# A change to a kernel

A Trainium2 kernel in raw Bass. Each change is traced through the code before it is run; then its result is given, and at the end why.

## The inputs

From the reference program:

~~~python
D_MODEL = 1024
BATCH = 1
SEQ = 256
DEPTH = 2
DEC_BATCH = 8
DEC_SEQ = 8
PAST_LEN = 2048
PAGE_SIZE = 128
N_MIXERS = 2
N_LAYERS_A = (DEPTH + 1) // 2
N_LAYERS_B = DEPTH // 2
A_HEADS = 8
A_KEY = 128
A_VAL = D_MODEL // A_HEADS
B_HEADS = 4
B_KEY = D_MODEL // 2 // B_HEADS
B_VAL = D_MODEL // B_HEADS
B_GATE_RANK = 16
B_GATE_NORMALIZER = 16.0
CHUNK = 16
MEM_LEN = 256
X_HEADS = 4
X_HEAD_DIM = D_MODEL // X_HEADS
N_EXPERTS = 16
N_GROUPS = 4
EXPERTS_PER_GROUP = N_EXPERTS // N_GROUPS
TOP_K = 2
D_EXPERT = 512
DN_ALPHA = (2 * DEPTH) ** 0.25
DN_BETA = (8 * DEPTH) ** -0.25
LN_EPS = 1e-5
RMS_EPS = 1e-6
A_IN = 2 * A_HEADS * A_KEY + A_HEADS * A_VAL + D_MODEL
B_IN = 2 * B_HEADS * B_KEY + B_HEADS * B_VAL + D_MODEL + B_GATE_RANK
kernel_name = "hgrn2_gla_memxattn_grouped_moe_step"
F32 = jnp.float32
_drawn_inputs = setup_inputs
def setup_inputs(seed: int = 0) -> dict:
    key = jax.random.key(seed)
    ks = iter(jax.random.split(key, 32))
    def nrm(shape, scale):
        return jax.random.normal(next(ks), shape, F32) * scale
    D = D_MODEL
    return {
        "x_prompt": nrm((BATCH, SEQ, D), 1.0),
        "x_sample": nrm((DEC_BATCH, DEC_SEQ, D), 1.0),
        "state_hgrn": nrm((N_LAYERS_A, DEC_BATCH, A_HEADS, A_KEY, A_VAL), 0.5),
        "state_gla": nrm((N_LAYERS_B, DEC_BATCH, B_HEADS, B_KEY, B_VAL), 1.0),
        "cache_mem_k": nrm((DEPTH, DEC_BATCH, MEM_LEN, X_HEADS, X_HEAD_DIM), 1.0),
        "cache_mem_v": nrm((DEPTH, DEC_BATCH, MEM_LEN, X_HEADS, X_HEAD_DIM), 1.0),
        "mem_prompt": nrm((BATCH, MEM_LEN, D), 1.0),
        "hgrn_w_in": nrm((N_LAYERS_A, D, A_IN), D ** -0.5),
        "hgrn_lb_logits": nrm((DEPTH + 1, A_HEADS * A_KEY), 0.1),
        "hgrn_norm_g": 1.0 + nrm((N_LAYERS_A, A_VAL), 0.02),
        "hgrn_w_out": nrm((N_LAYERS_A, A_HEADS * A_VAL, D), DN_BETA * (A_HEADS * A_VAL) ** -0.5),
        "gla_w_in": nrm((N_LAYERS_B, D, B_IN), D ** -0.5),
        "gla_w_gk2": nrm((N_LAYERS_B, B_GATE_RANK, B_HEADS * B_KEY), B_GATE_RANK ** -0.5),
        "gla_b_gk2": nrm((N_LAYERS_B, B_HEADS * B_KEY), 0.02),
        "gla_norm_g": 1.0 + nrm((N_LAYERS_B, B_VAL), 0.02),
        "gla_w_out": nrm((N_LAYERS_B, B_HEADS * B_VAL, D), DN_BETA * (B_HEADS * B_VAL) ** -0.5),
        "xattn_w_q": nrm((DEPTH, D, D), D ** -0.5),
        "xattn_w_kv": nrm((DEPTH, D, 2 * D), D ** -0.5),
        "xattn_w_o": nrm((DEPTH, D, D), DN_BETA * D ** -0.5),
        "router_w": nrm((D, N_EXPERTS), D ** -0.5),
        "router_bias": nrm((N_EXPERTS,), 0.01),
        "moe_w_gate": nrm((DEPTH, N_EXPERTS, D, D_EXPERT), D ** -0.5),
        "moe_w_up": nrm((DEPTH, N_EXPERTS, D, D_EXPERT), D ** -0.5),
        "moe_w_down": nrm((DEPTH, N_EXPERTS, D_EXPERT, D), DN_BETA * D_EXPERT ** -0.5),
        "ln_g": 1.0 + nrm((DEPTH, 3, D), 0.02),
        "ln_b": nrm((DEPTH, 3, D), 0.02),
    }
def setup_inputs(seed=0):
    import zlib
    import numpy as np
    out = dict(_drawn_inputs(seed))
    spreads = {}
    factors = {'hgrn_norm_g': 3.232, 'gla_b_gk2': 6.455, 'gla_norm_g': 8.0}
    for name, (base, spread) in spreads.items():
        noise = np.random.default_rng([zlib.crc32(name.encode()), seed]).standard_normal(out[name].shape)
        drawn = base * np.exp(spread * noise) if base else spread * noise
        out[name] = __import__('jax').numpy.asarray(drawn.astype(out[name].dtype))
    for name, factor in factors.items():
        out[name] = (out[name] * factor).astype(out[name].dtype)
    return out
~~~

## The kernel

This version passes the check below. Parts that the changes do not touch are left out, as marked.

~~~python
from contextlib import ExitStack
import concourse.bass as bass
from concourse import mybir
F32 = mybir.dt.float32
F32R = mybir.dt.float32r
I32 = mybir.dt.int32
U32 = mybir.dt.uint32
ACT = mybir.ActivationFunctionType
ALU = mybir.AluOpType
AX_X = mybir.AxisListType.X
P = 128
D = 1024
KT = D // P
# ... lines 14 to 17 left out
TILES = 3
# ... lines 19 to 22 left out
EXPERTS, GROUPS, EPG = 16, 4, 4
# ... lines 24 to 29 left out
NB = 512
# ... lines 31 to 43 left out
MR, MH = 8, 4
# ... lines 45 to 101 left out
def side_order(first, last):
    out = [(1 if first else -1, "cw", 0)]
    for j, (what, n) in sorted(SIDE.items()):
        if (what == "s" and first) or (what in "gt" and last):
            continue
        out.append((j, what, n))
# ... lines 108 to 117 stand in the diff
    with ExitStack() as ctx:
        def sb(name, shape, dt=F32):
            return ctx.enter_context(nc.sbuf_tensor(name, shape, dt))
        def sem(name):
            return ctx.enter_context(nc.semaphore(name))
        with nc.sbuf_tensor("raw", [P, NR, 4, NB], F32) as raw:
            pass
        w_lo = sb("w_lo", [P, NR, 4, NB], F32R)
        with nc.sbuf_tensor("hi_raw", [P, NH, 4, NB], F32) as hi_raw:
            pass
        w_hi = sb("w_hi", [P, NH, 4, NB], F32R)
        x = sb("x", [P, TILES, D])
        xt_hi = sb("xt_hi", [P, KT, TILES * P], F32R)
        xt_lo = sb("xt_lo", [P, KT, TILES * P], F32R)
        ln_gb = sb("ln_gb", [P, 2, D])
        ident = sb("ident", [P, P])
# ... lines 134 to 136 left out
        before = sb("before", [P, P])
# ... lines 138 to 154 left out
        r_hi = sb("r_hi", [P, KT, EXPERTS], F32R)
        r_lo = sb("r_lo", [P, KT, EXPERTS], F32R)
# ... lines 157 to 160 left out
        mean_var = sb("mean_var", [P, TILES, 2])
        rstd = sb("rstd", [P, TILES])
# ... lines 163 to 165 left out
        ps = ctx.enter_context(nc.psum_tensor("ps", [P, 8, 512], F32))
# ... lines 167 to 173 left out
        for l in range(LAYERS):
            H, V, VB, _ = mixer_shape(l)
# ... lines 176 to 205 left out
        st_moe = stage("moe", {
# ... lines 207 to 209 left out
            "y_hi": ([P, D], F32R), "y_lo": ([P, D], F32R),
# ... lines 211 to 213 left out
            "sc": ([P, TILES, EXPERTS], F32), "sel": ([P, TILES, EXPERTS], F32),
            "pair": ([P, TILES, GROUPS, 6], F32), "gs": ([P, TILES, GROUPS], F32),
            "gm": ([P, TILES], F32), "g": ([P, TILES, GROUPS], F32),
            "r1": ([P, TILES, EXPERTS], F32), "r2": ([P, TILES, EXPERTS], F32), "r3": ([P, TILES, EXPERTS], F32),
            "m1": ([P, TILES], F32), "pos": ([P, TILES, GROUPS], F32), "p2": ([P, TILES, GROUPS], F32),
            "mc": ([P, 1], F32), "mc2": ([P, 1], F32)})
        loaded = [sem(f"w_loaded{i}") for i in range(MR)]
        w_high = sem("w_high")
        w_low = sem("w_low")
        w_used = sem("w_used")
        evac = [sem("evac0"), sem("evac1")]
        xt_ps, xt_h, xt_l, xt_pad = sem("xt_ps"), sem("xt_h"), sem("xt_l"), sem("xt_pad")
        v_high = sem("v_high")
        consts_in, consts = sem("consts_in"), sem("consts")
        ident_made = sem("ident_made")
# ... lines 229 to 235 stand in the diff
        mx_sig, mx_fg, mx_ln, mx_scan = sem("mx_sig"), sem("mx_fg"), sem("mx_ln"), sem("mx_scan")
        mx_lr, mx_lrc, mx_z, mx_min = sem("mx_lr"), sem("mx_lrc"), sem("mx_z"), sem("mx_min")
        hd_t, hd_e, hd_tab, hd_kp, hd_qp = sem("hd_t"), sem("hd_e"), sem("hd_tab"), sem("hd_kp"), sem("hd_qp")
        hd_lev, hd_carry, hd_sc, hd_tr = sem("hd_lev"), sem("hd_carry"), sem("hd_sc"), sem("hd_tr")
        hd_sel, hd_kt, hd_u, hd_mid, hd_end = sem("hd_sel"), sem("hd_kt"), sem("hd_u"), sem("hd_mid"), sem("hd_end")
        hd_kh, hd_kl, hd_km, hd_vh, hd_vl = sem("hd_kh"), sem("hd_kl"), sem("hd_km"), sem("hd_vh"), sem("hd_vl")
        hd_in, hd_os, hd_sa = sem("hd_in"), sem("hd_os"), sem("hd_sa")
        hd_o, hd_us, hd_ss = sem("hd_o"), sem("hd_us"), sem("hd_ss")
        hd_sq, hd_og, hd_ms, hd_ln, hd_r = sem("hd_sq"), sem("hd_og"), sem("hd_ms"), sem("hd_ln"), sem("hd_r")
        hd_y, hd_hi, hd_fin = sem("hd_y"), sem("hd_hi"), sem("hd_fin")
        s0_in = [sem("s0_in0"), sem("s0_in1"), sem("s0_in2")]
        s0_out = [sem("s0_out0"), sem("s0_out1"), sem("s0_out2")]
        s_out = [sem("s_out0"), sem("s_out1")]
        at_z = sem("at_z")
        at_v = [sem(f"at_v{i}") for i in range(7)]
        at_tr, at_ka, at_kv = sem("at_tr"), sem("at_ka"), sem("at_kv")
        at_sc, at_max, at_exp, at_p = sem("at_sc"), sem("at_max"), sem("at_exp"), sem("at_p")
        at_vs, at_pt, at_pta, at_ptv, at_pv = sem("at_vs"), sem("at_pt"), sem("at_pta"), sem("at_ptv"), sem("at_pv")
        at_ona, at_onv, at_ot, at_oh, at_ol = sem("at_ona"), sem("at_onv"), sem("at_ot"), sem("at_oh"), sem("at_ol")
        rt_w, rt_c, rt_ps, rt_e, rt_g, rt_pos, rt_n, rt_comb = sem("rt_w"), sem("rt_c"), sem("rt_ps"), sem("rt_e"), sem("rt_g"), sem("rt_pos"), sem("rt_n"), sem("rt_comb")
        mo = [{k: sem(f"mo{l}_{k}") for k in (
# ... lines 257 to 295 left out
        def _(sp):
            def load(k, groups, src, dst=None):
# ... lines 298 to 305 left out
                sp.dma_start(raw[:, slot_of(k)] if dst is None else dst, src).then_inc(loaded[slot_of(k)], 16)
# ... lines 307 to 314 left out
            def dense(first, last, groups):
                for k in range(first, last):
                    l = 0 if k < CHUNKS0 else 1
                    n = k - keys_no(l)
                    if 0 <= n < KV_CHUNKS:
                        kind, n = ("k", n) if n < BATCHES else ("v", n - BATCHES + NH)
                        load(k, groups, memory(l, kind, n), raw[:, slot_of(k)].rearrange("p (t u) c -> p t u c", u=2))
                        if (kind, n) == ("k", 3):
                            values(l, 0)
                        elif (kind, n) == ("k", BATCHES - 1):
                            values(l, 1)
                            values(l, 2)
                        elif (kind, n) == ("v", 4):
                            sp.wait_ge(at_sc, 3 * l + 2)
                            values(l, 5)
                    else:
                        k2 = k - l * KV_CHUNKS - (KV_CHUNKS if n >= KV_CHUNKS else 0)
                        w, col = block_source(k2 // 2)
                        load(k, groups, chunk_of(w, col, k2 % 2))
                        if n == KV_CHUNKS + 1:
                            sp.wait_ge(at_sc, 3 * l + 3)
                            for n in range(6, BATCHES):
                                values(l, n)
# ... lines 338 to 363 left out
            for l in range(LAYERS):
                H, V, VB, _ = mixer_shape(l)
# ... lines 366 to 411 left out
        def _(pool):
            steps = [0]
            def link(ins):
                steps[0] += 1
                ins.then_inc(pool_step, 1)
                pool.wait_ge(pool_step, steps[0])
# ... lines 418 to 472 left out
            def load_ln(q):
                if q:
                    pool.wait_ge(ln_done, TILES * q)
                pool.dma_start(ln_gb[:, 0, :], a["ln_g"][q // 3, q % 3].partition_broadcast(P)).then_inc(ln_in, 16)
                pool.dma_start(ln_gb[:, 1, :], a["ln_b"][q // 3, q % 3].partition_broadcast(P)).then_inc(ln_in, 16)
# ... lines 478 to 548 left out
            for l in range(LAYERS):
                H, V, VB, _ = mixer_shape(l)
# ... lines 551 to 577 left out
        def _(act):
            splits = [0]
            def split(k, groups):
# ... lines 581 to 591 left out
                nc.scalar.activation(hi_at(hi_slot(k)), raw_at(r), ACT.Copy).then_inc(w_high, 1)
            def split_expert(l, j, g, first):
# ... lines 594 to 596 left out
                nc.scalar.activation(hi_at(j % MH), raw_at(j % MR), ACT.Copy).then_inc(w_high, 1)
            def split_next(n, g):
# ... lines 599 to 601 left out
                nc.scalar.activation(hi_at(hi_slot(k)), raw_at(slot_of(k)), ACT.Copy).then_inc(w_high, 1)
# ... lines 603 to 608 left out
                act.wait_ge(w_used, at(chunk_no(db) + 2, groups, GCH))
                return nc.scalar.activation(out, ins, func, **kw)
            def transposed(u, tiles):
                for kt in range(KT):
# ... lines 613 to 622 stand in the diff
                act.wait_ge(mo[l]["read"], added)
                rows, aside = x[0:n, t, :], st_moe["h"][0:n].rearrange("p e f -> p (e f)")
                nc.scalar.activation(aside, rows, ACT.Copy, scale=-1.0 / D, accum_out=mean_var[0:n, t, 0:1]).then_inc(ln_mean, 1)
                act.wait_ge(ln_mean, TILES * l + t + 1)
                nc.scalar.activation(aside, rows, ACT.Square, bias=mean_var[0:n, t, 0:1], accum_out=mean_var[0:n, t, 1:2]).then_inc(ln_var, 1)
                act.wait_ge(ln_var, TILES * q + t + 1)
                rs = rstd[0:n, t:t + 1]
                nc.scalar.activation(rs, mean_var[0:n, t, 1:2], ACT.Ln, bias=ln_eps[0:n, 0:1], scale=1.0 / D).then_inc(act_step, 1)
                act.wait_ge(act_step, TILES * q + t + 1)
                nc.scalar.activation(rs, rs, ACT.Exp, scale=-0.5).then_inc(ln_rstd, 1)
            def turned(u, t):
                n = live(t)
                per = NB // n
# ... lines 636 to 659 stand in the diff
                act.wait_ge(hd_t, c + 1 if l == 0 else 3)
                hs = slice(4 * c, 4 * c + 4)
                e, b = m["e"], m["b"][:, hs, :]
                nc.scalar.activation(e[:, 1, hs, :], e[:, 0, hs, :], ACT.Exp, scale=-gs)
# ... lines 664 to 668 left out
            def head_keys(l, h):
                m, n = st_mix[l], l * 8 + h
                act.wait_ge(hd_tr, n + 1)
                nc.scalar.activation(m["kt"][:, n % 2], ps[:, 2, 0:PROMPT], ACT.Copy).then_inc(hd_kt, 1)
                if h:
                    act.wait_ge(hd_km, n)
                nc.scalar.activation(high_low_keys(l)[0:96], ps[0:96, 2, PROMPT:2 * PROMPT].rearrange("p (f k) -> p f k", f=2), ACT.Copy).then_inc(hd_kh, 1)
            def head_rows(l, h):
                V, m, n = mixer_shape(l)[1], st_mix[l], l * 8 + h
                act.wait_ge(hd_in, n + 1)
                nc.scalar.activation(m["os"][:, 0], ps[:, 5, 0:2 * V], ACT.Copy).then_inc(hd_os, 1)
            def head_mid(l, h):
# ... lines 681 to 684 left out
                nc.scalar.activation(m["st"][:, n % 2, 0:V], ps[:, 3, 0:V], ACT.Copy).then_inc(hd_mid, 1)
# ... lines 686 to 693 left out
            def head_norm(l, h):
# ... lines 695 to 703 left out
                nc.scalar.activation(xt_hi[:, h * VB:(h + 1) * VB, 0:NT], m["y"][:], ACT.Copy).then_inc(hd_hi, 1)
# ... lines 705 to 707 left out
            for db in range(KV_BLOCKS):
# ... lines 709 to 711 left out
                block_out(db, None, st_kv["out"][:, par], ps[:, 4 * par:4 * par + 2, :], ACT.Copy).then_inc(evac[par], 1)
# ... lines 713 to 715 left out
            nc.scalar.activation(r_hi[:], router[:], ACT.Copy).then_inc(rt_w, 1)
# ... lines 717 to 719 left out
            for l in range(LAYERS):
# ... lines 721 to 725 left out
                def decay_args():
                    act.wait_ge(mx_lr, 1)
                    nc.scalar.activation(m["lr_t"], ps[0:16, 7, 0:NT], ACT.Copy).then_inc(mx_lrc, 1)
# ... lines 729 to 736 left out
                for nb in range(IN_BLOCKS[l]):
# ... lines 738 to 747 left out
                    elif kind == "v":
# ... lines 749 to 755 left out
                        nc.scalar.activation(m["v"][64:P, 2, c * NB:(c + 1) * NB], ps[0:64, 4 * par + 2, :], ACT.Copy).then_inc(v_high, 1)
# ... lines 757 to 787 left out
                for c in range(2):
# ... lines 789 to 791 left out
                    nc.scalar.activation(t_["qs"][:, 4 * c:4 * c + 4, :, 0:8], ps[:, b4:b4 + 4, PROMPT:NT].rearrange("p c (b i) -> p c b i", b=8),
                                         ACT.Copy).then_inc(evac[d2 % 2], 1)
                def keys_out(n):
                    for s in (0, 2):
# ... lines 796 to 798 left out
                        nc.scalar.activation(t_["kt"][:, n % KT_SLOTS, 2 * s:2 * s + 2, :], ps[:, key_bank(n, s), :].rearrange("p (b m) -> p b m", b=2),
                                             ACT.Copy).then_inc(at_ka, 1)
# ... lines 801 to 808 left out
                def prompt_pt(r):
                    act.wait_ge(at_pt, 8 * l + r + 1)
                    nc.scalar.activation(t_["pt"][:, r % 2, :, (r // 2) * P:(r // 2 + 1) * P],
                                         ps[:, (0, 1, 6, 7)[r], :].rearrange("p (h q) -> p h q", h=XH), ACT.Copy).then_inc(at_pta, 1)
                def samples_pt(r):
                    act.wait_ge(at_pt, 8 * l + 4 + 2 * r + 1)
                    nc.scalar.activation(t_["pts"][:, r, 0], ps[:, 6 - 2 * r, :].rearrange("p (h s) -> p h s", h=XH), ACT.Copy).then_inc(at_pta, 1)
                def rows_out(r):
# ... lines 817 to 820 left out
                    nc.scalar.activation(t_["rows"][:, r, 0:NB], ps[:, 6 - 2 * r, :], ACT.Copy).then_inc(at_ona, 1)
                def rows_back(r):
                    act.wait_ge(at_ot, 2 * l + r + 1)
                    nc.scalar.activation(xt_hi[:, :, PROMPT + 32 * r:PROMPT + 32 * r + 32].rearrange("p k (b i) -> p k b i", b=4),
                                         ps[:, 2 - 2 * r:4 - 2 * r, :].rearrange("p a (k b i) -> p (a k) b i", k=4, b=4)[:, :, :, 0:8],
                                         ACT.Copy).then_inc(at_oh, 1)
# ... lines 827 to 840 left out
                for c in range(2):
                    act.wait_ge(at_pv, 2 * l + c + 1)
                    nc.scalar.activation(xt_hi[:, 4 * c:4 * c + 4, 0:PROMPT], ps[:, 2 - 2 * c:4 - 2 * c, :].rearrange("p a (b q) -> p (a b) q", b=2),
                                         ACT.Copy).then_inc(at_oh, 1)
# ... lines 845 to 856 left out
                layer_norm(3 * l + 1, 3 + 3 * l, True)
                m, s = st_moe, mo[l]
                g0 = 0 if groups is None else groups
# ... lines 860 to 866 stand in the diff
                    split_expert(l, j, g0, True)
                def side(i, what, n, k, bank_no=7):
                    if what == "s":
# ... lines 870 to 872 left out
                    if what == "cw":
                        nc.scalar.activation(m["cw"][:], bank[:, 0:EPG], ACT.Copy).then_inc(s["read"], 1)
                    elif what == "pt":
                        nc.scalar.activation(m["pick_t"][:], bank[:, 0:TILES * P], ACT.Copy).then_inc(s["read"], 1)
                    elif what == "g":
                        nc.scalar.activation(m["xg"][:, n * NB:(n + 1) * NB], bank, ACT.Copy).then_inc(s["read"], 1)
                    else:
                        nc.scalar.activation(xt_hi[:, 4 * n:4 * n + 4, 0:P], bank.rearrange("p (k s) -> p k s", k=4), ACT.Copy).then_inc(s["xgh"], 1)
                def sums_out(g):
                    act.wait_ge(w_used, at(base, g, GCH))
                    nc.scalar.activation(m["y_hi"][:].rearrange("p (a c) -> p a c", a=2), ps[:, 4:6, :], ACT.Copy).then_inc(s["yh"], 1)
                def visit(i, first, last_one):
                    g = i if groups is None else groups + i
# ... lines 886 to 888 left out
                    for j in range(GCH):
# ... lines 890 to 894 left out
                        if j in T_AFTER:
                            e = T_AFTER[j]
                            act.wait_ge(s["t"], i * EPG + e + 1)
                            nc.scalar.activation(m["ht_hi"][:, e % 2], ps[:, 6, :].rearrange("p (k s) -> p k s", k=4), ACT.Copy).then_inc(s["hth"], 1)
# ... lines 899 to 901 left out
                        if first and 4 <= j < 4 + TILES:
                            act.wait_ge(s["xl"], TILES)
                            nc.scalar.activation(x[:, j - 4, :], x[:, j - 4, :], ACT.Copy, scale=ALPHA).then_inc(s["scaled"], 1)
# ... lines 905 to 931 left out
        def _(dve):
            splits, steps = [0], [0]
            def link(ins):
                steps[0] += 1
                ins.then_inc(dve_step, 1)
                dve.wait_ge(dve_step, steps[0])
            def split(k, groups):
                dve.wait_ge(w_high, at(k + 1, groups, GCH))
                nc.vector.tensor_tensor(lo_at(slot_of(k)), raw_at(slot_of(k)), hi_at(hi_slot(k)).bitcast(F32), ALU.subtract).then_inc(w_low, 1)
            def split_expert(k, j, g):
                dve.wait_ge(w_high, at(k + 1, g, GCH))
                nc.vector.tensor_tensor(lo_at(j % MR), raw_at(j % MR), hi_at(j % MH).bitcast(F32), ALU.subtract).then_inc(w_low, 1)
            def split_next(n, g):
                k = CHUNKS0 + n
                dve.wait_ge(w_high, at(k + GCH + 1, g, GCH))
                nc.vector.tensor_tensor(lo_at(slot_of(k)), raw_at(slot_of(k)), hi_at(hi_slot(k)).bitcast(F32), ALU.subtract).then_inc(w_low, 1)
# ... lines 948 to 954 left out
            def transposed(u, tiles):
                for kt in range(KT):
                    dve.wait_ge(xt_h, 8 * u + kt + 1)
                    nc.vector.tensor_tensor(xt_lo[:, kt, 0:tiles * P], ps[:, kt % 4, 0:tiles * P],
                                            xt_hi[:, kt, 0:tiles * P].bitcast(F32), ALU.subtract).then_inc(xt_l, 1)
# ... lines 960 to 968 left out
            def samples_pad(src):
                nc.vector.tensor_copy(xt_hi[:, :, NT:TILES * P], src).then_inc(xt_pad, 1)
            def tile_stats(t, c):
                n = live(t)
                return nc.vector.bn_stats(stats[0:n, t, 6 * c:6 * c + 6], x[0:n, t, c * NB:(c + 1) * NB])
# ... lines 974 to 983 left out
                link(ins)
            def tile_norm(q, t):
                n = live(t)
# ... lines 987 to 998 stand in the diff
                dve.wait_ge(ln_mean, TILES * l + t + 1)
                if t:
                    dve.wait_ge(ln_done, TILES * q + t)
                aside = st_moe["xg"][0:n, :]
                link(nc.vector.scalar_tensor_tensor(out=aside, in0=x[0:n, t, :], scalar=mean_var[0:n, t, 0:1], in1=ln_gb[0:n, 0, :],
                                                    op0=ALU.add, op1=ALU.mult))
# ... lines 1005 to 1037 stand in the diff
            nc.vector.memset(x[64:P, 2, :], 0.0).then_inc(x_pad, 1)
            transposed(0, 2)
            split_ahead(-1, None)
            for db in range(KV_BLOCKS):
                split_ahead(db, None)
                if db == 1:
# ... lines 1044 to 1049 left out
                    nc.vector.tensor_tensor(lb_rows[:], lb_rows[:], lb_tmp[:].unsqueeze(1).to_broadcast([P, 3, 8]), ALU.subtract).then_inc(consts, 1)
            transposed(1, TILES)
            dve.wait_ge(xt_l, 16)
            samples_pad(xt_lo[:, :, PROMPT:NT].bitcast(F32))
            dve.wait_ge(consts, 5)
            link(nc.vector.tensor_tensor(lb_tmp[:], lb_rows[:, 0, :], lb_rows[:, 1, :], ALU.add))
            link(nc.vector.tensor_tensor(lb_tmp[:], lb_tmp[:], lb_rows[:, 2, :], ALU.add))
# ... lines 1057 to 1061 left out
            nc.vector.tensor_tensor(r_lo[:], router[:], r_hi[:].bitcast(F32), ALU.subtract).then_inc(rt_w, 1)
            groups = None
            for l in range(LAYERS):
# ... lines 1065 to 1069 left out
                def scan(hh):
                    nc.vector.tensor_tensor_scan(m["b"][:, hh, :], carry[:], m["b"][:, hh, :], 0.0, ALU.mult, ALU.add).then_inc(mx_scan, 1)
                def gate_args(c):
                    hs = slice(4 * c, 4 * c + 4)
                    dve.wait_ge(mx_scan, 8 * l + 4 * c + 4)
                    for off, size, mid in ((0, CH, CH // 2), (PROMPT, 8, 4)):
                        end = PROMPT if off == 0 else NT
                        b, lo, hi = (x[:, hs, off:end].rearrange("p h (c i) -> p h c i", i=size) for x in (m["b"], m["e"][:, 0], m["e"][:, 3]))
# ... lines 1078 to 1102 left out
                for nb in range(IN_BLOCKS[l]):
# ... lines 1104 to 1125 left out
                    if kind == "f":
# ... lines 1127 to 1132 left out
                        nc.vector.tensor_scalar(m["k"][:, hs, :], m["b"][:, hs, :], -1.0, 1.0, ALU.mult, ALU.add).then_inc(mx_fg, 1)
                    if kind == "v":
                        dve.wait_ge(v_high, 2 * l + c + 1)
                        cols = m["v"][64:P, 2, c * NB:(c + 1) * NB]
                        nc.vector.tensor_tensor(cols, cols, ps[64:P, 4 * par + 2, :], ALU.add).then_inc(evac[par], 1)
# ... lines 1138 to 1184 left out
                def values_low():
# ... lines 1186 to 1188 left out
                    nc.vector.tensor_tensor(out[32:64, 1, :], v[96:P, 2, :], out[96:P, 0, :].bitcast(F32), ALU.subtract).then_inc(hd_vl, 1)
                def head_end(h):
# ... lines 1191 to 1195 left out
                    nc.vector.scalar_tensor_tensor(out=st[:, V:2 * V], in0=st[:, 0:V], scalar=m["d128"][:, h, 1:2],
                                                   in1=ps[:, 3, V:2 * V], op0=ALU.mult, op1=ALU.add).then_inc(hd_end, 1)
# ... lines 1198 to 1204 left out
                def head_out(h):
# ... lines 1206 to 1212 left out
                    nc.vector.tensor_tensor(xt_hi[:, rows, NT:TILES * P], m["y"][:, :, PROMPT:NT], xt_hi[:, rows, PROMPT:NT].bitcast(F32), ALU.subtract).then_inc(hd_fin, 1)
                def head_states(h, turns_of):
                    n = 8 * l + h
                    for f in turns_of:
                        dve.wait_ge(hd_us, us_done(l, h) + f + 1)
                        per = NB // V
# ... lines 1219 to 1256 left out
                        nc.vector.tensor_copy(t_["kt"][:, n % KT_SLOTS, 2 * s:2 * s + 2, :],
                                              ps[:, key_bank(n, s), :].rearrange("p (b m) -> p b m", b=2)).then_inc(at_kv, 1)
                def row_max(t, banks, scored):
# ... lines 1260 to 1262 left out
                    nc.vector.tensor_scalar(t_["mx"][:, t, :], t_["rs"][:, t, :], -float(D // XH) ** -0.5, None, ALU.mult).then_inc(at_max, 1)
# ... lines 1264 to 1275 left out
                def rows_out(r):
# ... lines 1277 to 1280 left out
                    nc.vector.tensor_copy(t_["rows"][:, r, NB:D], ps[:, 7 - 2 * r, :]).then_inc(at_onv, 1)
                def rows_back(r):
# ... lines 1283 to 1287 left out
                    nc.vector.tensor_tensor(xt_hi[:, :, NT + 32 * r:NT + 32 * r + 32].rearrange("p k (b i) -> p k b i", b=4), bank, high, ALU.subtract).then_inc(at_ol, 1)
# ... lines 1289 to 1308 left out
                for c in range(2):
                    dve.wait_ge(at_oh, 4 * l + c + 1)
                    nc.vector.tensor_tensor(xt_lo[:, 4 * c:4 * c + 4, 0:PROMPT], ps[:, 2 - 2 * c:4 - 2 * c, :].rearrange("p a (b q) -> p (a b) q", b=2),
                                            xt_hi[:, 4 * c:4 * c + 4, 0:PROMPT].bitcast(F32), ALU.subtract).then_inc(at_ol, 1)
# ... lines 1313 to 1318 left out
                split(splits[0], groups)
                splits[0] += 1
                rows_out(1)
                rows_back(1)
# ... lines 1323 to 1330 stand in the diff
                split_expert(base, 0, g0)
                dve.wait_ge(rt_e, l + 1)
                inverse(m["sc"][:])
                V_ = nc.vector
                link(V_.tensor_tensor(m["sel"][:], m["sc"][:], r_bias[:].unsqueeze(1).to_broadcast([P, TILES, EXPERTS]), ALU.add))
                sel = m["sel"][:].rearrange("p t (g e) -> p t g e", g=GROUPS)
                V_.tensor_tensor(m["pair"][:, :, :, 0:3], sel[:, :, :, 0:3], sel[:, :, :, 1:4], ALU.add)
                V_.tensor_tensor(m["pair"][:, :, :, 3:5], sel[:, :, :, 0:2], sel[:, :, :, 2:4], ALU.add)
                link(V_.tensor_tensor(m["pair"][:, :, :, 5:6], sel[:, :, :, 0:1], sel[:, :, :, 3:4], ALU.add))
# ... lines 1340 to 1379 left out
                def side(i, what, n, k, bank_no=7):
                    bank = ps[:, bank_no, :]
                    if what == "s":
# ... lines 1383 to 1385 left out
                        V_.tensor_tensor(cols, cols, bank[0:rows], ALU.add).then_inc(s["read"], 1)
                    elif what == "pt":
# ... lines 1388 to 1394 left out
                        V_.tensor_scalar(u_slot[:], u_slot[:], -float(P), None, ALU.add).then_inc(s["step"], 1)
                    elif what == "t":
                        dve.wait_ge(s["xgh"], 2 * i + n + 3)
                        V_.tensor_tensor(xt_lo[:, 4 * n:4 * n + 4, 0:P], bank.rearrange("p (k s) -> p k s", k=4),
                                         xt_hi[:, 4 * n:4 * n + 4, 0:P].bitcast(F32), ALU.subtract).then_inc(s["read"], 1)
                def sums_out(i):
                    dve.wait_ge(s["yh"], i)
                    V_.tensor_tensor(m["y_lo"][:].rearrange("p (a c) -> p a c", a=2), ps[:, 4:6, :],
                                     m["y_hi"][:].rearrange("p (a c) -> p a c", a=2).bitcast(F32), ALU.subtract).then_inc(s["yl"], 1)
                def visit(i, first, last_one):
# ... lines 1405 to 1408 left out
                    for j in range(GCH):
# ... lines 1410 to 1414 left out
                        if j in T_AFTER:
                            e = T_AFTER[j]
                            dve.wait_ge(s["hth"], i * EPG + e + 1)
                            V_.tensor_tensor(m["ht_lo"][:, e % 2], ps[:, 6, :].rearrange("p (k s) -> p k s", k=4),
                                             m["ht_hi"][:, e % 2].bitcast(F32), ALU.subtract).then_inc(s["htl"], 1)
# ... lines 1420 to 1460 left out
                if l == 0:
                    turned(4, 1)
                    turned(4, 2)
                    dve.wait_ge(xt_l, turns(4, 2) + 1)
# ... lines 1465 to 1467 left out
        def _(pe):
            mm = nc.tensor.matmul
            def three(out, hi_w, lo_w, hi_x, lo_x, start, stop, x_moves, shared=False):
                for n, (w, v) in enumerate(((hi_w, hi_x), (hi_w, lo_x), (lo_w, hi_x)) if x_moves else
                                           ((hi_w, hi_x), (lo_w, hi_x), (hi_w, lo_x))):
                    lhs, rhs = (w, v) if x_moves else (v, w)
                    ins = mm(out, lhs, rhs, start=start and n == 0, stop=stop and n == 2, skip_group_check=shared)
                return ins
            def tile_products(par, r, rh, kc, kt, t):
                start, stop = kt == 0, kt == KT - 1
                if t == 2:
                    if kt:
                        mm(ps[0:64, 4 * par + 2, :], xt_hi[:, kt, PROMPT:NT], w_lo[:, r, kc, :], start=False, stop=False)
                    ins = mm(ps[:, 4 * par + 2, :], xt_hi[:, kt, PROMPT:TILES * P], w_hi[:, rh, kc, :], start=start, stop=stop)
                    if kt == 0:
                        ins = mm(ps[0:64, 4 * par + 2, :], xt_hi[:, kt, PROMPT:NT], w_lo[:, r, kc, :], start=False, stop=False)
# ... lines 1484 to 1490 stand in the diff
                for half in range(2):
                    k = chunk_no(db) + half
                    pe.wait_ge(w_low, at(k + 1, groups, GCH))
# ... lines 1494 to 1499 stand in the diff
                                cols = slice(n * P, (n + 1) * P)
                                ins = three(ps[:, 4 * par + n, 0:NT], w_hi[:, rh, kc, cols], w_lo[:, r, kc, cols],
                                            xt_hi[:, kt, 0:NT], xt_lo[:, kt, 0:NT], start, stop, True)
                        else:
                            for t in range(tiles):
                                ins = tile_products(par, r, rh, kc, kt, t)
                    ins.then_inc(w_used, 1)
# ... lines 1507 to 1515 left out
            def second_half(db, groups, heads):
# ... lines 1517 to 1520 left out
                    pe.wait_ge(hd_fin, heads[0] + kt // heads[1] + 1)
                    for t in range(TILES):
                        ins = tile_products(db % 2, slot_of(k), hi_slot(k), kc, kt, t)
# ... lines 1524 to 1540 stand in the diff
            def keep_busy(count, bank):
                pe.wait_ge(rt_w, 1)
                rows = r_hi[:].rearrange("p k e -> p (k e)")
# ... lines 1544 to 1570 stand in the diff
                        pe.wait_ge(xt_l, 8 * u + kt - 3)
                    for t in range(tiles):
                        ins = nc.tensor.transpose(ps[:, kt % 4, t * P:(t + 1) * P], src[:, t, kt * P:(kt + 1) * P], ident[:])
                    ins.then_inc(xt_ps, 1)
                pe.wait_ge(xt_l, 8 * u + 8)
# ... lines 1576 to 1627 left out
            def head_output(l, h):
                H, V, VB, _ = mixer_shape(l)
# ... lines 1630 to 1652 left out
            def head_samples(l, h, turns_of):
                V, VB, m, n = mixer_shape(l)[1], mixer_shape(l)[2], st_mix[l], l * 8 + h
                per = NB // V
# ... lines 1656 to 1669 left out
            def head_mean(l, h):
                H, V, VB, _ = mixer_shape(l)
# ... lines 1672 to 1691 left out
            for l in range(LAYERS):
                H, V, VB, _ = mixer_shape(l)
# ... lines 1694 to 1729 left out
                for h in range(H):
# ... lines 1731 to 1743 left out
                    if h == 0:
                        keep_busy(9 if l == 0 else 5, 4)
                    head_samples(l, h, (0, 1))
                half_tile(last, groups, 0, 1, (8 * l, VB))
                if l == 1:
                    head_samples(l, H - 1, (2, 3))
                half_tile(last, groups, 0, 2, (8 * l, VB))
                head_mean(l, H - 1)
# ... lines 1752 to 1758 stand in the diff
                t_ = st_att
                def keys_in(n):
                    k = keys_no(l) + n
                    pe.wait_ge(loaded[slot_of(k)], at(16 * loads_of(k), groups, 16 * GCH // MR))
                    rows = raw[:, slot_of(k)].rearrange("p (t u) c -> p t (u c)", u=2)
                    for s in range(4):
                        if n == KT_SLOTS and s >= 2:
                            pe.wait_ge(at_exp, 4 * l + 2)
                        elif n:
                            pe.wait_ge(at_ka if s % 2 == 0 else at_kv, key_copies(l, n - 1, s))
                        for b2 in range(2):
                            for mh in range(2):
                                ins = nc.tensor.transpose(ps[:, key_bank(n, s), b2 * MEM + mh * P:b2 * MEM + (mh + 1) * P],
                                                          rows[:, mh, (2 * s + b2) * P:(2 * s + b2 + 1) * P], ident[:])
# ... lines 1773 to 1856 left out
                sample_values(1)
                samples_rows(1)
                pe.wait_ge(at_ol, 4 * (l + 1))
                dense(db + 4, groups, "N")
# ... lines 1861 to 1867 stand in the diff
                pe.wait_ge(rt_c, l + 1)
                for t in range(TILES):
                    ins = nc.tensor.transpose(ps[:, 5, t * EXPERTS:(t + 1) * EXPERTS], m["rt"][:, t * P:(t + 1) * P], ident[0:EXPERTS, 0:EXPERTS])
                ins.then_inc(rt_ps, 1)
                m, s = st_moe, mo[l]
                keep_busy(12, 6)
# ... lines 1874 to 1880 left out
                keep_busy(15, 6)
# ... lines 1882 to 1910 left out
                def visit(i, first, last_one):
# ... lines 1912 to 1915 left out
                    for j, (what, e, half) in enumerate(MOE_ORDER):
                        hi, lo = hi_at(j % MH), lo_at(j % MR)
# ... lines 1918 to 1950 left out
                for k, (what, n, bank) in enumerate((("g", 0, 7), ("g", 1, 6), ("t", 0, 2), ("t", 1, 3))):
# ... lines 1952 to 1958 left out
                keep_busy(9, 0)
                for n in range(6):
                    side(nl + 1, "s", n, nl * 12 + 13 + n, (7, 6, 0, 1, 2, 3)[n])
                groups = nl + 1 if groups is None else groups + nl + 1
                if l == 0:
                    db = first_block(1)
                    def turn_next(t):
                        pe.wait_ge(ln_done, TILES * 2 + t + 1)
# ... lines 1967 to 1973 stand in the diff
                        k = chunk_no(db) + half
                        pe.wait_ge(w_low, at(k + 1, groups, GCH))
                        pe.wait_ge(xt_l, turns(4, t) + half + 1 if t < 2 else turns(4, t) + 1)
# ... lines 1977 to 1979 left out
                    keep_busy(14, 4)
# ... lines 1981 to 1983 left out
                    keep_busy(7, 2)
# ... lines 1985 to 2015 left out
~~~

## The check

Each version is built for the chip and then run in the instruction-level simulator with its race detector on. The run must end, and the outputs must be finite and agree with the reference within bounds. A version can fail by a data race, a semaphore race, a deadlock, NaN or inf, wrong values, a read of memory that it has not written, or a refusal by the build. The simulator fills memory that was never written with NaN and refuses most reads of bytes that still belong to an earlier tile.

## Change 1, to the kernel above

~~~diff
--- before.py
+++ after.py
@@ -108,10 +108,13 @@
     return out
 def live(t):
     return P if t < 2 else NT - 2 * P
+NORM_ORDER = (2, 0, 1)
+def nth(q, t):
+    return TILES * q + (NORM_ORDER.index(t) if q % 3 < 2 else t)
 def turns(u, t):
-    return 16 + 5 * (u - 2) + 2 * t
-def turn_bank0(u, t):
-    return (4, 6, 3)[t] if u == 4 else (0, 2, 7)[t]
+    return 16 + 5 * (u - 2) + (2 * t if u == 4 else (1, 3, 0)[t])
+def turn_bank(u, t, half):
+    return (4, 6, 3)[t] + half if u == 4 else ((6, 4), (5, 7), (7,))[t][half]
 def at(static, groups, per):
     return static if groups is None else groups * per + static
 def decoder_step(nc, a):
@@ -229,7 +232,7 @@
         mem_in, x_in, x_pad = sem("mem_in"), sem("x_in"), sem("x_pad")
         kv_out = [sem("kv_out0"), sem("kv_out1")]
         ln_tile = sem("ln_tile")
-        ln_mean = sem("ln_mean")
+        ln_mean, ln_half = sem("ln_mean"), sem("ln_half")
         ln_in, ln_var, ln_rstd, ln_done = sem("ln_in"), sem("ln_var"), sem("ln_rstd"), sem("ln_done")
         dve_step, act_step, pool_step = sem("dve_step"), sem("act_step"), sem("pool_step")
         y_out = sem("y_out")
@@ -613,10 +616,10 @@
                     act.wait_ge(xt_ps, 8 * u + kt + 1)
                     nc.scalar.activation(xt_hi[:, kt, 0:tiles * P], ps[:, kt % 4, 0:tiles * P], ACT.Copy).then_inc(xt_h, 1)
             def tile_rstd(q, t):
-                act.wait_ge(ln_var, TILES * q + t + 1)
+                act.wait_ge(ln_var, nth(q, t) + 1)
                 rs = rstd[0:live(t), t:t + 1]
                 nc.scalar.activation(rs, rs, ACT.Ln).then_inc(act_step, 1)
-                act.wait_ge(act_step, TILES * q + t + 1)
+                act.wait_ge(act_step, nth(q, t) + 1)
                 nc.scalar.activation(rs, rs, ACT.Exp, scale=-0.5).then_inc(ln_rstd, 1)
             def tile_sums(l, t, added):
                 n, q = live(t), 3 * l + 2
@@ -636,24 +639,23 @@
                 for half in range(KT // per):
                     act.wait_ge(xt_ps, turns(u, t) + half + 1)
                     nc.scalar.activation(xt_hi[:, per * half:per * (half + 1), t * P:t * P + n],
-                                         ps[:, turn_bank0(u, t) + half, :].rearrange("p (k s) -> p k s", s=n), ACT.Copy).then_inc(xt_h, 1)
+                                         ps[:, turn_bank(u, t, half), :].rearrange("p (k s) -> p k s", s=n), ACT.Copy).then_inc(xt_h, 1)
             def layer_norm(q, u, moe=False):
                 def rows_hi(t):
-                    act.wait_ge(ln_done, TILES * q + t + 1)
+                    act.wait_ge(ln_done, nth(q, t) + 1)
                     nc.scalar.activation(st_moe["xn_hi"][:, t, :], x[:, t, :], ACT.Copy).then_inc(mo[q // 3]["xh"], 1)
+                tile_rstd(q, 2)
+                turned(u, 2)
+                if moe:
+                    rows_hi(2)
                 tile_rstd(q, 0)
-                tile_rstd(q, 1)
-                if u:
-                    turned(u, 0)
                 if moe:
                     rows_hi(0)
-                tile_rstd(q, 2)
-                if u:
-                    turned(u, 1)
-                    turned(u, 2)
+                turned(u, 0)
+                tile_rstd(q, 1)
+                turned(u, 1)
                 if moe:
                     rows_hi(1)
-                    rows_hi(2)
             def gate_exps(l, c):
                 H, V, VB, gs = mixer_shape(l)
                 m = st_mix[l]
@@ -860,7 +862,7 @@
                 for j in range(2):
                     split_expert(l, j, g0, True)
                 act.wait_ge(rt_ps, 2 * l + 1)
-                nc.scalar.activation(m["rt"][:], ps[0:EXPERTS, 4, 0:TILES * P], ACT.Copy).then_inc(rt_c, 1)
+                nc.scalar.activation(m["rt"][:], ps[0:EXPERTS, 0, 0:TILES * P], ACT.Copy).then_inc(rt_c, 1)
                 act.wait_ge(rt_ps, 2 * l + 2)
                 nc.scalar.activation(m["sc"][:].rearrange("p t e -> p (t e)"), ps[:, 5, 0:TILES * EXPERTS], ACT.Exp, scale=-1.0).then_inc(rt_e, 1)
                 for j in range(2, MH):
@@ -987,12 +989,14 @@
                 link(nc.vector.bn_aggr(mean_var[0:n, t, :], stats[0:n, t, :]))
                 nc.vector.tensor_scalar(rstd[0:n, t:t + 1], mean_var[0:n, t, 1:2], LN_EPS, None, ALU.add).then_inc(ln_var, 1)
                 dve.wait_ge(ln_in, 32 * (q + 1))
-                xt = x[0:n, t, :]
-                link(nc.vector.scalar_tensor_tensor(out=xt, in0=xt, scalar=mean_var[0:n, t, 0:1], in1=ln_gb[0:n, 0, :],
-                                                    op0=ALU.subtract, op1=ALU.mult))
-                dve.wait_ge(ln_rstd, TILES * q + t + 1)
-                nc.vector.scalar_tensor_tensor(out=xt, in0=xt, scalar=rstd[0:n, t:t + 1], in1=ln_gb[0:n, 1, :],
-                                               op0=ALU.mult, op1=ALU.add).then_inc(ln_done, 1)
+                parts = ((0, NB), (NB, D)) if t == NORM_ORDER[-1] else ((0, D),)
+                for a0, a1 in parts:
+                    xt = x[0:n, t, a0:a1]
+                    link(nc.vector.scalar_tensor_tensor(out=xt, in0=xt, scalar=mean_var[0:n, t, 0:1], in1=ln_gb[0:n, 0, a0:a1],
+                                                        op0=ALU.subtract, op1=ALU.mult))
+                    dve.wait_ge(ln_rstd, nth(q, t) + 1)
+                    nc.vector.scalar_tensor_tensor(out=xt, in0=xt, scalar=rstd[0:n, t:t + 1], in1=ln_gb[0:n, 1, a0:a1],
+                                                   op0=ALU.mult, op1=ALU.add).then_inc(ln_done if a1 == D else ln_half, 1)
             def tile_scale(l, t):
                 n, q = live(t), 3 * l + 2
                 dve.wait_ge(ln_in, 32 * (q + 1))
@@ -1005,33 +1009,34 @@
                 dve.wait_ge(ln_rstd, TILES * q + t + 1)
                 nc.vector.scalar_tensor_tensor(out=x[0:n, t, :], in0=aside, scalar=rstd[0:n, t:t + 1], in1=ln_gb[0:n, 1, :],
                                                op0=ALU.mult, op1=ALU.add).then_inc(ln_done, 1)
-            def turned(u, t):
+            def turned(u, t, halves=(0, 1)):
                 n = live(t)
                 per = NB // n
-                for half in range(KT // per):
+                for half in halves[0:KT // per]:
                     dve.wait_ge(xt_h, turns(u, t) + half + 1)
                     hi = xt_hi[:, per * half:per * (half + 1), t * P:t * P + n]
                     nc.vector.tensor_tensor(xt_lo[:, per * half:per * (half + 1), t * P:t * P + n],
-                                            ps[:, turn_bank0(u, t) + half, :].rearrange("p (k s) -> p k s", s=n), hi.bitcast(F32), ALU.subtract).then_inc(xt_l, 1)
+                                            ps[:, turn_bank(u, t, half), :].rearrange("p (k s) -> p k s", s=n), hi.bitcast(F32), ALU.subtract).then_inc(xt_l, 1)
             def block_norm(db, groups, q, u):
                 par = db % 2
-                for t in range(TILES):
-                    if t < 2:
-                        dve.wait_ge(ln_tile, 2 * (q - q // 3) + t + 1)
+                for n, t in enumerate(NORM_ORDER):
+                    if n < 2:
+                        dve.wait_ge(ln_tile, 2 * (q - q // 3) + n + 1)
                     else:
+                        turned(u, 2)
                         dve.wait_ge(w_used, at(chunk_no(db) + 2, groups, GCH))
                     ins = add_tile(db, t, 1)
-                    if t == 2:
+                    if n == 2:
                         ins.then_inc(evac[par], 1)
                         dve.wait_ge(evac[par], db // 2 + 1)
                     else:
                         link(ins)
                     link(tile_stats(t, 1))
                     tile_norm(q, t)
-                    if t == 1:
-                        turned(u, 0)
-                turned(u, 1)
-                turned(u, 2)
+                turned(u, 0, (0,))
+                turned(u, 1, (0,))
+                turned(u, 0, (1,))
+                turned(u, 1, (1,))
             def inverse(t):
                 link(nc.vector.tensor_scalar(t, t, 1.0, None, ALU.add))
                 link(nc.vector.reciprocal(t, t))
@@ -1323,8 +1328,8 @@
                 add_block(db + 4, groups)
                 block_norm(db + 5, groups, 3 * l + 1, 3 + 3 * l)
                 m, s = st_moe, mo[l]
-                for t in range(TILES):
-                    dve.wait_ge(s["xh"], t + 1)
+                for n, t in enumerate(NORM_ORDER):
+                    dve.wait_ge(s["xh"], n + 1)
                     nc.vector.tensor_tensor(m["xn_lo"][:, t, :], x[:, t, :], m["xn_hi"][:, t, :].bitcast(F32), ALU.subtract).then_inc(s["xl"], 1)
                 base = CHUNKS0 if l == 0 else CHUNKS1
                 g0 = 0 if groups is None else groups
@@ -1484,7 +1489,7 @@
                     return ins
                 toks = slice(t * P, (t + 1) * P)
                 return three(ps[:, 4 * par + t, :], w_hi[:, rh, kc, :], w_lo[:, r, kc, :], xt_hi[:, kt, toks], xt_lo[:, kt, toks], start, stop, False)
-            def dense(db, groups, mode, tiles=TILES):
+            def dense(db, groups, mode, tiles=TILES, u=None):
                 par = db % 2
                 if db >= 2:
                     pe.wait_ge(evac[par], db // 2)
@@ -1494,6 +1499,8 @@
                     r, rh = slot_of(k), hi_slot(k)
                     for kc in range(4):
                         kt = 4 * half + kc
+                        if u is not None:
+                            rows_ready(u, kt)
                         start, stop = kt == 0, kt == KT - 1
                         if mode == "T":
                             for n in range(4):
@@ -1524,17 +1531,17 @@
                 ins.then_inc(w_used, 1)
             def tile_block(db, groups, t):
                 par = db % 2
-                if t == 0:
+                if t == NORM_ORDER[0]:
                     pe.wait_ge(evac[par], db // 2)
                 for half in range(2):
                     k = chunk_no(db) + half
-                    if t == 0:
+                    if t == NORM_ORDER[0]:
                         pe.wait_ge(w_low, at(k + 1, groups, GCH))
                     r, rh = slot_of(k), hi_slot(k)
                     for kc in range(4):
                         kt = 4 * half + kc
                         ins = tile_products(par, r, rh, kc, kt, t)
-                if t < 2:
+                if t != NORM_ORDER[-1]:
                     ins.then_inc(ln_tile, 1)
                 else:
                     ins.then_inc(w_used, 2)
@@ -1544,27 +1551,31 @@
                 for n in range(count):
                     mm(ps[:, bank, :].rearrange("p (a c) -> p a c", a=4), rows, rows.unsqueeze(1).to_broadcast([P, 4, P]), start=True, stop=True)
             def turn(q, u, t):
-                pe.wait_ge(ln_done, TILES * q + t + 1)
                 n = live(t)
                 per = NB // n
                 for kt in range(KT):
-                    ins = nc.tensor.transpose(ps[:, (0, 2, 7)[t] + kt // per, (kt % per) * n:(kt % per + 1) * n], x[0:n, t, kt * P:(kt + 1) * P], ident[0:n, 0:n])
+                    if t == NORM_ORDER[-1] and kt == 0:
+                        pe.wait_ge(ln_half, q - q // 3 + 1)
+                    elif kt == (4 if t == NORM_ORDER[-1] else 0):
+                        pe.wait_ge(ln_done, nth(q, t) + 1)
+                    ins = nc.tensor.transpose(ps[:, turn_bank(u, t, kt // per), (kt % per) * n:(kt % per + 1) * n], x[0:n, t, kt * P:(kt + 1) * P], ident[0:n, 0:n])
                     if kt % per == per - 1:
                         ins.then_inc(xt_ps, 1)
-                if t == 2:
-                    keep_busy(5, 5 if q % 3 < 2 else 4)
-                    pe.wait_ge(xt_l, turns(u, t) + 1)
+                    if t == NORM_ORDER[-1] and kt == 3:
+                        keep_busy(3, 0)
             def block_norm(db, groups, q, u):
+                tile_block(db, groups, 2)
                 tile_block(db, groups, 0)
+                turn(q, u, 2)
                 tile_block(db, groups, 1)
                 pe.wait_ge(evac[(db - 1) % 2], (db - 1) // 2 + 1)
-                if q % 3 == 0:
-                    keep_busy(9, 7)
                 turn(q, u, 0)
-                tile_block(db, groups, 2)
+                keep_busy(9, 0)
                 turn(q, u, 1)
-                keep_busy(18 if q % 3 == 0 else 20, 7)
-                turn(q, u, 2)
+                keep_busy(3, 0)
+            def rows_ready(u, kt):
+                if kt % 4 == 0:
+                    pe.wait_ge(xt_l, 16 + 5 * (u - 2) + (3 if kt == 0 else 5))
             def transpose_in(u, src, tiles):
                 for kt in range(KT):
                     if kt >= 4:
@@ -1752,7 +1763,7 @@
                 db = last
                 second_half(db, groups, (8 * l, VB))
                 block_norm(db + 1, groups, 3 * l, 2 + 3 * l)
-                dense(db + 2, groups, "T")
+                dense(db + 2, groups, "T", u=2 + 3 * l)
                 dense(db + 3, groups, "T")
                 for d in (db + 2, db + 3):
                     pe.wait_ge(evac[d % 2], d // 2 + 1)
@@ -1861,7 +1872,8 @@
                 block_norm(db + 5, groups, 3 * l + 1, 3 + 3 * l)
                 pe.wait_ge(rt_w, 2)
                 for kt in range(KT):
-                    ins = three(ps[0:EXPERTS, 4, 0:TILES * P], r_hi[:, kt, :], r_lo[:, kt, :], xt_hi[:, kt, :], xt_lo[:, kt, :],
+                    rows_ready(3 + 3 * l, kt)
+                    ins = three(ps[0:EXPERTS, 0, 0:TILES * P], r_hi[:, kt, :], r_lo[:, kt, :], xt_hi[:, kt, :], xt_lo[:, kt, :],
                                 kt == 0, kt == KT - 1, True)
                 ins.then_inc(rt_ps, 1)
                 m, s = st_moe, mo[l]
@@ -1967,7 +1979,7 @@
                         n = live(t)
                         per = NB // n
                         for kt in range(KT):
-                            ins = nc.tensor.transpose(ps[:, turn_bank0(4, t) + kt // per, (kt % per) * n:(kt % per + 1) * n], x[0:n, t, kt * P:(kt + 1) * P], ident[0:n, 0:n])
+                            ins = nc.tensor.transpose(ps[:, turn_bank(4, t, kt // per), (kt % per) * n:(kt % per + 1) * n], x[0:n, t, kt * P:(kt + 1) * P], ident[0:n, 0:n])
                             if kt % per == per - 1:
                                 ins.then_inc(xt_ps, 1)
                     def first_values(t, half):
~~~

### Trace

1. Hunks in order.
 - `NORM_ORDER`, `nth`, `turns`, `turn_bank`: the norm's tile order becomes 2, 0, 1; transposes for u≠4 go to bank 7 (t=2), banks 6 and 4 (t=0), banks 5 and 7 (t=1).
 - New semaphore `ln_half`.
 - `tile_rstd`: `ln_var` and `act_step` counts go through `nth`.
 - ACT `turned` uses `turn_bank`; `layer_norm` is reordered.
 - ACT reads the router result from bank 0 instead of 4.
 - `tile_norm` splits tile 1 into two column halves.
 - DVE `turned` gains `halves`; DVE `block_norm` is reordered.
 - The `xn_lo` loop follows `NORM_ORDER`.
 - `dense` gains `u`; `tile_block` is gated on tile 2 and closed on tile 1.
 - `turn`, PE `block_norm`, `rows_ready`; the old `xt_l` wait in `turn` goes.
 - `dense(db + 2, ..., u=...)`, router in bank 0, and `turn_next` naming.

2. Transpose counts. `transpose_in` for u=0 and 1 leaves `xt_ps` at 16. For u=2, PE runs `turn` for 2 (n=64, per=8, one increment, 17), 0 (18, 19), 1 (20, 21). `turns(2, t)` is 17, 19, 16 for t=0, 1, 2, so ACT waits are 17, then 18 and 19, then 20 and 21, in its order 2, 0, 1. For u=4 the old order stays: bases 26, 28, 30. For u=5 the base is 31 and for u=6 it is 36. The counts agree.

3. `xt_l` comes from DVE in the order t2, t0 half 0, t1 half 0, t0 half 1, t1 half 1, so 17 to 21 for u=2. `rows_ready` waits for 19 at kt=0 and 21 at kt=4. kt 0..3 needs all of tile 2 and the first halves of tiles 0 and 1, which is exactly three increments. All five cover kt 4..7. DVE's own waits on `xt_h` are 17, 18, 20, 19, 21, each met by the right ACT copy or a later one.

4. Norm counts. For q=0, `ln_var`, `ln_rstd` and `ln_done` step in order 2, 0, 1; `nth` gives 0, 1, 2 for these. For q=2, `tile_sums` uses `TILES * q + t + 1`, and `nth` reduces to that when q%3 is 2. `ln_half` rises once per call, and `q - q // 3 + 1` is 1, 2, 3, 4 for q=0, 1, 3, 4. `ln_done` rises only on `a1 == D`, so three per norm, and `load_ln` still waits for the last reader of `ln_gb`.

5. Could the new split race inside x? PE reads `x[0:n, 1, 0:512]` after `ln_half` while DVE rewrites columns 512 to 1024: disjoint. kt=4 waits for `ln_done`. In each half the second DVE operation reads what the first wrote, and `link` puts a completion wait between them, which the Trainium skill's Vector engine page requires for a same-engine read after write.

6. Does the interleaving deadlock? DVE `tile_norm(q, 0)` needs the second `ln_rstd`; ACT reaches it after `turned(u, 2)`, which needs PE `turn(q, u, 2)`, which needs the first `ln_done` only. DVE `tile_norm(q, 1)` needs the third `ln_rstd`, behind ACT `turned(u, 0)`, behind PE `turn(q, u, 0)`, which needs `ln_done` 2, `tile_block` 1 and the `evac` of db-1. That evac belongs to the block added before `block_norm` on DVE. `turned(u, 2)` on DVE precedes the `w_used` wait but depends only on ACT work already released. `rows_hi(0)` before `turned(u, 0)` waits for `ln_done` 2. No cycle among printed lines.

7. Banks of the products. `dense(db + 2)` and `dense(db + 3)` follow a block of odd parity; the old code also wrote tile 2's product and then bank 2 transposes before it was added, which only fits par=1. So the products of tiles 0, 1, 2 are in banks 4, 5, 6. `turn` 0 writes 6 and 4: `add_tile` for tiles 2 and 0 is finished before `ln_done` 2. `turn` 1 half 0 writes bank 5, behind `ln_half`, after tile 1's add. Half 1 writes bank 7, which held tile 2's transpose; DVE `turned(u, 2)` read it before `tile_norm(q, 1)` and ACT before that by `xt_h`. `ln_done` 3 follows linked DVE work, so both reads are over.

8. Is bank 7 or bank 6 taken too early? Bank 7 is first written by `turn(q, u, 2)` behind `ln_done` 1, hence after all earlier DVE work. Bank 6 is different: tile 2's product used to start after tile 0's `ln_done`; now it starts at once after `evac[par]` and `w_low`. For q=1, `dense(db + 4)` sits behind `at_ol` 4(l+1), and `samples_pt` and `rows_out` reads of banks 4 to 7 feed that count. For q=0, `second_half` waits for the last `hd_fin`. The banks of `head_samples`, and whether the last `head_states` comes before `head_out` on DVE, are left out. The head sequence on PE ends in `head_mean` after the last `head_samples`, which is consistent with reads finished, but this is not proven by printed lines.

9. Operands of products. ACT writes `xt_hi` columns 256 to 320 only after `turn` 2, which PE issues after `tile_block` 2; the Trainium skill's TensorE page says matmuls complete in program order, so the `xt_ps` increment covers them. Columns 0 to 256 are rewritten after `tile_block` 1. `w_used` += 2 now rides on tile 1, the last one issued, so no weight slot is freed early; DVE waits for it before adding tile 1. `ln_tile` rises on tiles 2 and 0, and DVE waits 1 and 2 in that order.

10. The removed `xt_l` wait. After q=0 PE next runs `dense(db + 2, "T", u=2 + 3 * l)` in banks 0 to 3, with rows gated. `dense(db + 3)` writes banks 4 to 7, which still hold transposes until DVE reads them; the kt=4 gate of the preceding block already waited for all five. After q=1 the router loop calls `rows_ready` per kt, so bank 5 (router transposes) and `keep_busy(12, 6)` are also behind all five.

11. Bank 0. `keep_busy(9, 0)`, `keep_busy(3, 0)` and the router write it after the `evac` wait for db-1, whose banks are 0 to 2. The router output is 16 partitions by 384 fp32 columns, inside one bank, and its kt=0 product has start set. ACT copies bank 0 into `rt` at `rt_ps` odd counts; PE then waits `rt_c` before continuing. The reader and writer moved together.

12. `xn_hi` and `xn_lo`. `rows_hi` runs 2, 0, 1 and DVE waits `xh` 1, 2, 3 in the same order. `rows_hi(2)` reads all 128 partitions of tile 2; partitions 64 and up were zeroed with `x_pad`. The printed consumer waits `s["xl"]` for `TILES`; PE's wait before the gather is left out, and only a per-tile count there would matter. All attention storage under the stage is done by then through `at_ol`.

13. The forecast: the counts, gates and bank hand-overs balance. The riskiest new access is tile 1's second-half transpose into bank 7, closed by `pe.wait_ge(ln_done, nth(q, t) + 1)` behind DVE's `turned(u, 2)`. What remains open is the earlier use of bank 6 for q=0, with a data race as its failure. A pass is expected.

Verdict before the run: it passes the check (chance of passing: 81 in 100).

### Result

The version passed the check.

## Why change 1 passed

A near version failed with a data race:

~~~text
PsumBankConflict: PSUM bank conflict (core 0): PE WRITE(ps) and the earlier DVE READ(ps) both use PSUM bank 1, partitions 0-31, and nothing orders them: the earlier instruction is DVE instruction #294 and engine PE is only synchronized with DVE instructions through #293.
Prior Instruction I-4009 : DVE TensorTensor wait:S[xt_h]>=19 out=[dt.float32r@xt_lo_set+1536:[[3072, 128], [384, 4], [1, 128]]] in=[dt.float32@ps_set+512:[[4096, 128], [1, 512]], dt.float32@xt_hi_set+1536:[[3072, 128], [384, 4], [1, 128]]] op=AluOpType.subtract  update:S[xt_l]++1
[cut]
~~~

From that version to this one (the hunks that bear on the fault; one other is left out):

~~~diff
--- before.py
+++ after.py
@@ -114,6 +114,6 @@
 def turns(u, t):
     return 16 + 5 * (u - 2) + (2 * t if u == 4 else (1, 3, 0)[t])
-def turn_bank0(u, t):
-    return (4, 6, 3)[t] if u == 4 else (0, 2, 7)[t]
+def turn_bank(u, t, half):
+    return (4, 6, 3)[t] + half if u == 4 else ((6, 4), (5, 7), (7,))[t][half]
 def at(static, groups, per):
     return static if groups is None else groups * per + static
@@ -640,5 +640,5 @@
                     act.wait_ge(xt_ps, turns(u, t) + half + 1)
                     nc.scalar.activation(xt_hi[:, per * half:per * (half + 1), t * P:t * P + n],
-                                         ps[:, turn_bank0(u, t) + half, :].rearrange("p (k s) -> p k s", s=n), ACT.Copy).then_inc(xt_h, 1)
+                                         ps[:, turn_bank(u, t, half), :].rearrange("p (k s) -> p k s", s=n), ACT.Copy).then_inc(xt_h, 1)
             def layer_norm(q, u, moe=False):
                 def rows_hi(t):
@@ -863,5 +863,5 @@
                     split_expert(l, j, g0, True)
                 act.wait_ge(rt_ps, 2 * l + 1)
-                nc.scalar.activation(m["rt"][:], ps[0:EXPERTS, 4, 0:TILES * P], ACT.Copy).then_inc(rt_c, 1)
+                nc.scalar.activation(m["rt"][:], ps[0:EXPERTS, 0, 0:TILES * P], ACT.Copy).then_inc(rt_c, 1)
                 act.wait_ge(rt_ps, 2 * l + 2)
                 nc.scalar.activation(m["sc"][:].rearrange("p t e -> p (t e)"), ps[:, 5, 0:TILES * EXPERTS], ACT.Exp, scale=-1.0).then_inc(rt_e, 1)
@@ -1017,5 +1017,5 @@
                     hi = xt_hi[:, per * half:per * (half + 1), t * P:t * P + n]
                     nc.vector.tensor_tensor(xt_lo[:, per * half:per * (half + 1), t * P:t * P + n],
-                                            ps[:, turn_bank0(u, t) + half, :].rearrange("p (k s) -> p k s", s=n), hi.bitcast(F32), ALU.subtract).then_inc(xt_l, 1)
+                                            ps[:, turn_bank(u, t, half), :].rearrange("p (k s) -> p k s", s=n), hi.bitcast(F32), ALU.subtract).then_inc(xt_l, 1)
             def block_norm(db, groups, q, u):
                 par = db % 2
@@ -1559,9 +1559,9 @@
                     elif kt == (4 if t == NORM_ORDER[-1] else 0):
                         pe.wait_ge(ln_done, nth(q, t) + 1)
-                    ins = nc.tensor.transpose(ps[:, turn_bank0(u, t) + kt // per, (kt % per) * n:(kt % per + 1) * n], x[0:n, t, kt * P:(kt + 1) * P], ident[0:n, 0:n])
+                    ins = nc.tensor.transpose(ps[:, turn_bank(u, t, kt // per), (kt % per) * n:(kt % per + 1) * n], x[0:n, t, kt * P:(kt + 1) * P], ident[0:n, 0:n])
                     if kt % per == per - 1:
                         ins.then_inc(xt_ps, 1)
                     if t == NORM_ORDER[-1] and kt == 3:
-                        keep_busy(3, 6)
+                        keep_busy(3, 0)
             def block_norm(db, groups, q, u):
                 tile_block(db, groups, 2)
@@ -1571,7 +1571,7 @@
                 pe.wait_ge(evac[(db - 1) % 2], (db - 1) // 2 + 1)
                 turn(q, u, 0)
-                keep_busy(9, 6)
+                keep_busy(9, 0)
                 turn(q, u, 1)
-                keep_busy(3, 6)
+                keep_busy(3, 0)
             def rows_ready(u, kt):
                 if kt % 4 == 0:
@@ -1874,5 +1874,5 @@
                 for kt in range(KT):
                     rows_ready(3 + 3 * l, kt)
-                    ins = three(ps[0:EXPERTS, 4, 0:TILES * P], r_hi[:, kt, :], r_lo[:, kt, :], xt_hi[:, kt, :], xt_lo[:, kt, :],
+                    ins = three(ps[0:EXPERTS, 0, 0:TILES * P], r_hi[:, kt, :], r_lo[:, kt, :], xt_hi[:, kt, :], xt_lo[:, kt, :],
                                 kt == 0, kt == KT - 1, True)
                 ins.then_inc(rt_ps, 1)
~~~

The riskiest point is the early gate. `rows_ready` lets PE start `dense(db + 2, ..., "T")` at kt=0 on `xt_l` 19, while two transposes, the second halves of tiles 0 and 1, may still be unread. That block writes `ps[:, 4 * par + n, 0:NT]` with par 0, so banks 0 to 3. The line that keeps this safe is `((6, 4), (5, 7), (7,))[t][half]`: every transpose of this norm lies in banks 4 to 7. `dense(db + 3)` takes those banks only after the kt=4 gate, 21.

The near version had `(0, 2, 7)[t]` plus half, so tile 0's second half stood in bank 1. The message's DVE read waits `xt_h` 19, starts at `ps_set+512` (bank 1) and writes `xt_lo` from 1536, which is kt 4, tile 0. It gives increment 20, and PE is ordered only after the one before. The message does not name the PE write; it is likely the n=1 product at kt=0. The rule, from the message and the PSUM page, is that two engines on one bank and quadrant need an order.

The change also moves `keep_busy` out of bank 6 and the router out of bank 4, since both now hold transposes.

On a chip. No chip run of this version is shown, and a pass in the simulator leaves that open.

The trace in hindsight. The forecast was right. Steps 3, 7 and 10 together decided it: three increments open kt 0 to 3, transposes sit in banks 4 to 7, and `dense(db + 3)` follows the gate of five. The trace never joined them into the key point, that banks 0 to 3 are free of transposes at the early gate, and step 13 named tile 1's half in bank 7 as the riskiest access instead. Step 11 argued bank 0 only from the `evac` wait; the emptied banks matter as much.

Step 8 for q=0, part of step 6 (who adds db-1 there) and step 12's consumer rested on left-out lines. The pass settles step 8's bank 6 doubt for the simulator only.

To carry over. When a wait for all reads of a PSUM hand-over is split into a partial gate, list the banks still unread at the first gate and compare them with every bank that the released matmuls write.
